# A change to a kernel

A Trainium2 kernel in raw Bass. Each change is traced through the code before it is run; then its result is given, and at the end why.

## The inputs

From the reference program:

~~~python
D_MODEL = 1024
BATCH = 1
SEQ = 2048
DEPTH = 1
RW_HEADS = 8
RW_HEAD_DIM = 64
RW_WIDTH = RW_HEADS * RW_HEAD_DIM
DECAY_LORA = 64
AAA_LORA = 64
GATE_LORA = 128
GN_EPS = 64e-5
NSA_HEADS = 8
NSA_KV_HEADS = 2
NSA_HEAD_DIM = 64
NSA_WIDTH = NSA_HEADS * NSA_HEAD_DIM
NSA_KV_WIDTH = NSA_KV_HEADS * NSA_HEAD_DIM
CMP_BLOCK = 32
CMP_STRIDE = 16
SEL_BLOCK = 64
N_SELECT = 8
WINDOW = 512
Q_BLOCK = 128
N_NSA_BRANCH = 3
FORCE_SCORE = 1e6
NEG_INF = -1e30
N_GROUPS = 4
EXPERTS_PER_GROUP = 8
N_EXPERTS = N_GROUPS * EXPERTS_PER_GROUP
TOP_K = 2
D_EXPERT = 512
ROW_BLOCK = 128
PLE_DIM = 256
NORM_EPS = 1e-6
RW_SIZES = (RW_WIDTH, RW_WIDTH, RW_WIDTH, DECAY_LORA, AAA_LORA, GATE_LORA)
REST_SIZES = (NSA_WIDTH, NSA_KV_WIDTH, NSA_KV_WIDTH, NSA_KV_WIDTH, NSA_KV_WIDTH,
              NSA_KV_WIDTH, NSA_KV_WIDTH, N_NSA_BRANCH * NSA_HEADS, D_MODEL, D_MODEL)
RW_IN = 3 * RW_WIDTH + DECAY_LORA + AAA_LORA + GATE_LORA
kernel_name = 'hybrid_rwkv7_nsa_hiermoe_block'
~~~

The reference program's inputs, by name, type and shape:

~~~text
x: float32 [1, 2048, 1024]
p: float32 [1, 1, 2048, 256]
g_mix: float32 [1, 1024]
w_in: float32 [1, 1024, 5144]
mu_shift: float32 [1, 1792]
rw_w0: float32 [1, 512]
rw_w2: float32 [1, 64, 512]
rw_a0: float32 [1, 512]
rw_a2: float32 [1, 64, 512]
rw_g2: float32 [1, 128, 512]
rw_k_k: float32 [1, 512]
rw_k_a: float32 [1, 512]
rw_r_k: float32 [1, 8, 64]
rw_ln_w: float32 [1, 512]
rw_ln_b: float32 [1, 512]
cmp_pos_k: float32 [1, 32, 64]
cmp_pos_v: float32 [1, 32, 64]
cmp_k_w1: float32 [1, 2048, 64]
cmp_k_w2: float32 [1, 64, 64]
cmp_v_w1: float32 [1, 2048, 64]
cmp_v_w2: float32 [1, 64, 64]
nsa_gate_b: float32 [1, 24]
w_up_rwkv: float32 [1, 512, 1024]
w_up_nsa: float32 [1, 512, 1024]
w_out: float32 [1, 1024, 1024]
g_ffn: float32 [1, 1024]
w_group: float32 [1, 1024, 4]
b_group: float32 [1, 4]
w_router: float32 [1, 1024, 32]
b_router: float32 [1, 32]
w_exp_gate_up: float32 [1, 32, 1024, 1024]
w_exp_down: float32 [1, 32, 512, 1024]
w_ple_proj: float32 [1, 256, 1024]
g_ple_norm: float32 [1, 1024]
g_ple_gate_in: float32 [1, 1024]
w_ple_gate: float32 [1, 1024, 1024]
g_final: float32 [1024]
~~~

## The kernel

This version passes the check below. Parts that the changes do not touch are left out, as marked.

~~~python
from contextlib import ExitStack
import math
import numpy as np
import concourse.bass as bass
from concourse import mybir
F32 = mybir.dt.float32
F32R = mybir.dt.float32r
I32 = mybir.dt.int32
ALU = mybir.AluOpType
ACT = mybir.ActivationFunctionType
AX = mybir.AxisListType
P = 128
D = 1024
S = 2048
DC = D // P
NT = S // P
# ... lines 17 to 23 left out
NSA_HEADS, KV_HEADS = 8, 2
Q_PER_KV = NSA_HEADS // KV_HEADS
# ... lines 26 to 33 left out
SLOPES = [2.0 ** (-8.0 * (h + 1) / NSA_HEADS) for h in range(NSA_HEADS)]
# ... lines 35 to 40 left out
class Chain:
# ... lines 42 to 53 left out
        self.before, self.per = self.n, per
        self.base, self.n = i * per + self.n, 0
    def end(self, trips):
        assert self.n == self.per, (self.n, self.per)
        self.base, self.n = 0, self.before + trips * self.per
class Stage:
    def __init__(self, nc, ctx, name):
        self.nc, self.ctx, self.name, self.numbers = nc, ctx, name, []
    def sb(self, name, shape, dt=F32):
        return self.ctx.enter_context(self.nc.sbuf_tensor(f"{self.name}_{name}", shape, dt))
    def ps(self, name, shape, dt=F32):
        return self.ctx.enter_context(self.nc.psum_tensor(f"{self.name}_{name}", shape, dt))
# ... lines 66 to 97 left out
def build_identity(pool, ident, seen):
    pool.memset(ident[:, :], 0.0).then_inc(seen, 1)
# ... lines 100 to 102 left out
CH = P
# ... lines 104 to 116 left out
class Fill:
    def __init__(self):
# ... lines 119 to 126 left out
        self.at = {job: n for n, job in enumerate(self.jobs)}
        for n, job in enumerate(self.jobs):
            table = self.turn_no if job[0] == "turn" else self.tile_no
# ... lines 130 to 140 left out
        at = self.first[lead]
# ... lines 142 to 145 left out
        for upto, goal in ((SLOTS * (QCH - 1) - 4, self.first[self.at[("cols", 1, N_RW)]]),
# ... lines 147 to 149 left out
            n, begin, done = upto - done, at, upto
            for s in range(n):
                end = begin + (goal - begin) * (s + 1) // n
# ... lines 153 to 163 left out
def stage_front(nc, A, Z, x_t, early):
    H = RW_HEADS
    F = Fill()
# ... lines 167 to 170 left out
    with ExitStack() as ctx:
        st = Stage(nc, ctx, "fr")
# ... lines 173 to 207 left out
        ident = st.sb("ident", [P, P])
# ... lines 209 to 238 left out
        flat = lambda t: t.rearrange("p h t -> p (h t)")
# ... lines 240 to 245 left out
        def width(j):
            return N_GATE if j == GATE_TILE else P
# ... lines 248 to 263 left out
        def _(sync):
            def load_w(m):
# ... lines 266 to 271 left out
                sync.dma_start(w_raw[:, m % 2, :, 0:width(j)], W[:, :, col:col + width(j)]).then_inc(w_in[m % 2], 16)
# ... lines 273 to 289 left out
            def ended(n, kind, q, j):
# ... lines 291 to 295 left out
                sync.dma_start(rows[:, q * QT:(q + 1) * QT], zs[0:width(j), m % ZS, :]).then_inc(z_out[m % ZS], 16)
# ... lines 297 to 435 left out
        def _(pe):
# ... lines 437 to 479 left out
            def mean(c):
                pe.wait_ge(o_ok, c + 1)
                pe.matmul(cb[:, 0, :], average[:, :], flat(o[:, c % 2, :, :]), start=True, stop=True).then_inc(mean_made, 1)
# ... lines 483 to 551 left out
            def chunk(c):
# ... lines 553 to 653 left out
                for i in range(PAIRS):
                    dst = [eb[s * HD:(s + 1) * HD, 0, i * HD:(i + 1) * HD] for s in range(2)]
# ... lines 656 to 663 left out
                for i in range(PAIRS):
                    dst = [xb[s * HD:(s + 1) * HD, 0, i * CH:(i + 1) * CH] for s in range(2)]
# ... lines 666 to 692 left out
        def _(act):
            a = Chain(act, acted)
            def high(m):
# ... lines 696 to 701 left out
                act.copy(w_h[:, m % 2, :, 0:cols_].bitcast(F32R), w_raw[:, m % 2, :, 0:cols_]).then_inc(wh_ok, 1)
            def square(q, t):
# ... lines 704 to 706 left out
                act.activation(junk[:, :], x_t[:, t, :], ACT.Square, accum_out=stat[:, 0, t:t + 1]).then_inc(squares, 1)
# ... lines 708 to 710 left out
            def ended(n, kind, q, j):
                act.wait_ge(filled, n + 1)
                if kind == "turn":
                    t, h = j // 2, j % 2
                    if q:
                        act.copy(x_t[:, t, 4 * h * P:4 * (h + 1) * P], fb[:, n % 2, :]).then_inc(turn_kept, 1)
                        return
                    act.copy(hT_h[:, 4 * h:4 * h + 4, t * P:(t + 1) * P].bitcast(F32R), by4(fb[:, n % 2, :])).then_inc(turn_h, 1)
# ... lines 719 to 722 left out
                if ROW_Q <= j * P < ROW_Q + NSA_W:
                    act.activation(zs[:, m % ZS, :], fb[:, n % 2, :], ACT.Copy, scale=q_scale[:, j - ROW_Q // P:j - ROW_Q // P + 1]).then_inc(tile_out, 1)
                else:
                    act.copy(zs[0:width(j), m % ZS, :], fb[0:width(j), n % 2, :]).then_inc(tile_out, 1)
# ... lines 727 to 732 left out
            def split(q, c):
# ... lines 734 to 739 left out
                act.copy(hT_h[:, c, :].rearrange("p (a t) -> p a t", a=QCH).bitcast(F32R), x_t[:, :, c * P:(c + 1) * P]).then_inc(split_h, 1)
# ... lines 741 to 745 left out
            def center_square(c):
# ... lines 747 to 749 left out
                act.activation(flat(tt[:, :, :]), flat(o[:, c % 2, :, :]), ACT.Square).then_inc(sqo_ok, 1)
            def decays(c):
# ... lines 752 to 760 left out
                for i in range(PAIRS):
                    ins = act.activation(aa[:, i, :], cb[:, 1, i * P:(i + 1) * P], ACT.Sigmoid, bias=par[:, A0, i:i + 1])
# ... lines 763 to 766 left out
                act.activation(flat(sq[:, :, :]), flat(kk[:, :, :]), ACT.Square).then_inc(sq_ok, 1)
            def gate(c):
# ... lines 769 to 771 left out
                act.copy(flat(go[:, c % 2, :, :]), cb[:, 0, :]).then_inc(go_ok, 1)
            def norm_roots(c, post):
# ... lines 774 to 779 left out
                if post >= 0:
                    ins = act.activation(nv[:, 1, :], cb[:, 1, CH:2 * CH], ACT.Sqrt, bias=eps[:, 0:1], scale=1.0 / HD)
                ins.then_inc(nv_ok, 1)
            def exps(c):
# ... lines 784 to 787 left out
                act.activation(flat(e2[:, :, :]), flat(cm[:, :, :]), ACT.Exp, scale=DECAY_SCALE)
                act.activation(flat(cm[:, :, :]), flat(cm[:, :, :]), ACT.Exp, scale=-DECAY_SCALE)
                act.activation(flat(el[:, :, :]), flat(sg[:, :, :]), ACT.Exp, scale=-DECAY_SCALE)
                if c >= 2:
                    act.wait_ge(s_ok, c)
                act.activation(dec[:, c % 2, :, :], dec_t[:, :, :], ACT.Exp, scale=-DECAY_SCALE).then_inc(ex_ok, 1)
# ... lines 794 to 814 left out
            def chunk(c):
# ... lines 816 to 818 left out
                for n, src in enumerate((xb[:, 0, :], xb[:, 1, :], eb[:, 0, :])):
                    act.wait_ge(turned, 3 * c + n + 1)
                    act.copy(flat(tok[:, n, :, :]), src).then_inc(tok_ok, 1)
# ... lines 822 to 833 left out
                for i, at in ((0, 0), (2, 0), (1, B32)):
                    act.copy(C64[quad(i), :, at:at + B32], by32(eb[quad(i), 1, 0:H * B32])).then_inc(c1_ok, 1)
# ... lines 836 to 839 left out
                for i in (1, 3):
                    act.copy(X2[quad(i), :, :], by32(xb[quad(i), 1, 0:H * B32])).then_inc(x2_ok, 1)
                slot()
                act.wait_ge(i2_made, c + 1)
                act.copy(C64[quad(1), :, 0:B32], by32(eb[quad(1), 1, 0:H * B32])).then_inc(c2_ok, 1)
# ... lines 845 to 849 left out
                act.copy(X3[half(1), :, :], by64(xb[half(1), 1, :])).then_inc(x3_ok, 1)
                slot()
                act.wait_ge(w_made, c + 1)
                act.copy(flat(Wt[:, :, :]), cb[:, 1, :]).then_inc(wt_ok, 1)
# ... lines 854 to 861 left out
                act.copy(flat(o[:, k, :, :]), xb[:, 0, :]).then_inc(o_ok, 1)
# ... lines 863 to 870 left out
            act.activation(nv[:, 1, :], cb[:, 1, CH:2 * CH], ACT.Sqrt, bias=eps[:, 0:1], scale=1.0 / HD).then_inc(nv_ok, 1)
        @block.vector
        def _(dve):
            v = Chain(dve, vec)
            wide = lambda t, n: t.rearrange("p (i o) -> p i o", o=1).to_broadcast([t.shape[0], t.shape[1], n])
            per = lambda n: wide(par[:, n, :], CH)
            def low(m):
# ... lines 878 to 880 left out
                cols_ = width(F.jobs[tile_at[m]][2])
# ... lines 882 to 920 left out
            def shift_2(c):
                v.link(dve.tensor_tensor(sh[:, :, :], sh[:, :, :], wide(mu[:, :], CH), ALU.mult))
# ... lines 923 to 927 left out
            def center(c):
                dve.wait_ge(mean_made, c + 1)
                dve.tensor_tensor(flat(o[:, c % 2, :, :]), flat(o[:, c % 2, :, :]), cb[:, 0, :], ALU.subtract).then_inc(cen_ok, 1)
            def cumulate(c):
                dve.wait_ge(lw_ok, c + 1)
                v.link(dve.tensor_tensor_scan(flat(cum[:, :, :]), flat(reset[:, :, :]), flat(sg[:, :, :]), 0.0, ALU.mult, ALU.add))
# ... lines 934 to 981 left out
            def bonus_out(c):
                dve.wait_ge(rk_made, c + 1)
                v.link(dve.tensor_tensor(flat(bonus[:, c % 2, :, :]), cb[:, 0, :], flat(sh[:, 8:12, :]), ALU.mult))
# ... lines 985 to 1045 left out
            def chunk(c):
# ... lines 1047 to 1051 left out
                for s in range(2):
                    own = slice(s * HD, (s + 1) * HD)
                    ins = dve.tensor_tensor(mid[own, :, own], state[own, :, :], wide(dec[own, k, 0, :], HD), ALU.mult)
# ... lines 1055 to 1077 left out
                dve.transpose(flat(D2[:, 1, :, :]), flat(D2[:, 0, :, :])).then_inc(d1_ok, 1)
# ... lines 1079 to 1112 left out
                dve.tensor_copy(flat(U[:, :, :]), cb[:, 0, :]).then_inc(u_ok, 1)
# ... lines 1114 to 1125 left out
                dve.tensor_tensor(state[:, :, :], state[:, :, :], wide(dec[:, k, 1, :], HD), ALU.mult).then_inc(s_ok, 1)
# ... lines 1127 to 1139 left out
            scale_keys(NCH + 1, NCH - 1)
            affine(NCH - 1)
            add_bonus(NCH - 1)
            gated(NCH - 1)
CMP_BLOCK, CMP_STRIDE, SEL_BLOCK, N_SELECT, WINDOW = 32, 16, 64, 8, 512
N_CMP = (S - CMP_BLOCK) // CMP_STRIDE + 1
N_SEL = S // SEL_BLOCK
# ... lines 1147 to 1152 stand in the diff
            "act": {"exp": 2.1, "exps": -8.15, "turn_p": -3.05, "out": -0.1, "back": 2.25, "turn_y": 5.25, "take": 1.95},
            "dve": {"mask": 0.1, "scores": -10.1, "inverse": -8.1, "select": 0.25, "totals": 1.2},
            "pool": {"normalise": -3.6, "add_heads": -2.9, "open": -0.15, "choose": 2.35, "bias": -2.7, "add": 2.7, "take_q": -0.05}}
    SHORT = {"pe": {"weigh": 2.35, "score": 0.7, "scores": -9.55, "turn_p": -4.3, "out": -0.65, "back": 2.3, "turn_y": 5.4},
             "act": {"exp": 1.7, "exps": -8.6, "turn_p": -4.35, "out": -0.55, "back": 2.4, "turn_y": 5.65, "take": 2.5},
             "dve": {"mask": 0.2, "scores": -10.05, "inverse": -8.5, "select": 2.4, "totals": -0.6},
             "pool": {"normalise": -7.35, "add_heads": -2.8, "open": -0.05, "choose": 3.85, "bias": -1.45, "add": 2.2, "take_q": 1.4}}
    SPREAD = {"first_from": 0, "first_to": -0.1, "second_from": -0.1, "second_to": 3.4, "local_from": 2.8, "local_to": -0.25, "short_local_from": -0.2, "short_local_share": 0.57, "short_after": 1.1, "short_before": 2.25}
    def __init__(self):
# ... lines 1162 to 1164 left out
        for n, (t, g) in enumerate(pairs):
# ... lines 1166 to 1168 left out
        self.at = {unit: u for u, unit in enumerate(self.units)}
        self.first, self.block = [], []
        for u, (t, g, b) in enumerate(self.units):
            self.first.append(len(self.block))
            if self.in_halves(u):
                for heads in ((0, 1), (2, 3)):
                    self.block += [(u, heads, tuple(range(kb, min(kb + 2, t + 1)))) for kb in range(0, t + 1, 2)]
            else:
                self.block += [(u, tuple(range(Q_PER_KV)), (kb,)) for kb in range(self.low(u), t + 1)]
        self.n = len(self.block)
        self.first.append(self.n)
        f = self.first
        self.small = self.at[WINDOW // P + 1, KV_HEADS - 1, SEL] + 1
        self.runs_at, self.run_end, self.begin, self.last = {}, [], [], []
        total = 0
# ... lines 1184 to 1193 stand in the diff
                    begin = max(begin, step if part else self.last[u - 1])
                for i, (h, at, wide) in enumerate(runs):
                    step = max(begin + i * max(end - begin, 1) / len(runs), self.taken(u, h, at, wide) - 1)
                    assert step < self.needed(u, h)
                    self.runs_at.setdefault(step, []).append((total, u, h, at, wide, at + wide == width))
                    if i == part == 0:
                        self.begin.append(step)
                    total += 1
            self.last.append(step)
            self.run_end.append(total)
        self.out_step = [0] * len(pairs)
        later = self.n + 2 * self.FRONTS_APART
        for n in reversed(range(len(pairs))):
            t, g = pairs[n]
            u = self.at[t, g, SEL]
            later = min(self.begin[u] - (self.TABLE_STEPS if self.reused(u) else 7 if t else 6), later - self.FRONTS_APART)
            self.out_step[n] = later
        self.out_step[0] = max(self.out_step[0], self.out_step[1] - self.FRONTS_APART)
        orders = {"pe": [], "act": [], "dve": [], "pool": []}
        cut = f[self.at[RUN // P - 1, 0, WIN]]
# ... lines 1214 to 1224 left out
        for n, (t, g) in enumerate(pairs):
# ... lines 1226 to 1236 left out
            put(max(self.begin[self.at[t, g, SEL]], out + 6), "bias", t, g, engines=("pool",))
            if g == 0 and t + 2 < NT:
                put(self.last[self.at[t + 2, 1, SEL]], "take_q", t, 0, engines=("pool",))
        for u, (t, g, b) in enumerate(self.units):
            put(f[u + 1], "back", t, 2 * g + b, engines=("pe", "act"))
            put(f[u + 1], "add", t, 2 * g + b, engines=("pool",))
            put(self.needed(u, Q_PER_KV - 1), "totals", t, 2 * g + b, engines=("dve",))
# ... lines 1244 to 1246 left out
        for step in sorted(self.runs_at):
# ... lines 1248 to 1257 left out
        for before, after in zip(pairs, pairs[1:]):
# ... lines 1259 to 1266 left out
    def y_home(self, t):
        return t % self.Y_RING if t >= RUN // P else (1, 4, 3, 2, 0, 1, 4, 3)[t]
# ... lines 1269 to 1271 left out
    def width(self, u):
        return (self.units[u][0] + 1 - self.low(u)) * P
    def home(self, u):
# ... lines 1275 to 1277 left out
        return 1 if b == SEL else 0, RUN * (u // 2 % 2) if b == SEL and t < RUN // P else 0
    def in_halves(self, u):
        t, _, b = self.units[u]
        return b == SEL and t >= RUN // P
    def half(self, u):
        return (self.units[u][0] + 2) // 2
    def needed(self, u, h):
        return self.first[u] + (h // 2 * self.half(u) if self.in_halves(u) else 0)
    def taken(self, u, h, at, wide):
        side, column = self.home(u)
        need = 0
        for v in range(u):
            other, start = self.home(v)
            end = min(column + at + wide, start + self.width(v))
            if other == side and max(column + at, start) < end:
                blocks = (end - start + P - 1) // P
                need = max(need, self.needed(v, h) + ((blocks + 1) // 2 if self.in_halves(v) else blocks))
        return need
    def table_free(self, u):
        column, ends = self.home(u)[1], [0]
        for v in range(u):
            start = self.home(v)[1]
            if self.units[v][2] == SEL and max(column, start) < min(column + self.width(u), start + self.width(v)):
                ends.append(self.run_end[v])
        return max(ends)
    def reused(self, u):
        return 4 <= u < len(self.units) and self.in_halves(u)
# ... lines 1305 to 1311 left out
    def place_of_runs(self, u):
# ... lines 1313 to 1320 left out
        if self.in_halves(u - 1):
            return f[u - 1] + spread["local_from"], f[u - 1] + self.half(u - 1) + spread["local_to"]
        if u > self.at[RUN // P, KV_HEADS - 1, SEL]:
# ... lines 1324 to 1329 left out
def stage_nsa(nc, A, Z, shared, early):
    G, R = KV_HEADS, Q_PER_KV
    outer = ExitStack()
    with outer:
        kp = Stage(nc, outer, "at")
        k_hi, k_lo = (kp.sb(n, [P, 2, G, S]) for n in ("k_hi", "k_lo"))
# ... lines 1336 to 1339 left out
        ident = kp.sb("ident", [P, P])
        KINDS = ((ROW_KW, ROW_VW), (ROW_KS, ROW_VS))
        F = Plan()
        WK = WINDOW + P
# ... lines 1344 to 1349 left out
        qf = take(QF * R * P).rearrange("p (k h t) -> p k h t", k=QF, h=R)
        t_cmp, keep_t, force_t = take(256), take(64), take(64)
        t_win, rows_ok = kp.sb("t_win", [P, WK]), kp.sb("rows_ok", [P, 1])
        overlap, pair = kp.sb("overlap", [P, N_SEL]), kp.sb("pair", [P, HD])
        q_raw = kp.sb("q_raw", [P, G, R, P])
        q_s = kp.sb("q_s", [P, 2, G, R, P])
        q_in, q_high, q_ok = (kp.lasting_sem(n, Z["whole"]) for n in ("q_in", "q_high", "q_ok"))
        qf_in = [kp.lasting_sem(f"qf_in{k}", Z["whole"]) for k in range(QF)]
        def q_rows(t, g):
            return Z["z"][ROW_Q + g * R * HD:ROW_Q + (g + 1) * R * HD, :].rearrange("(h d) s -> d h s", d=HD)[:, :, t * P:(t + 1) * P]
# ... lines 1360 to 1368 left out
        def split_q(pool, o):
# ... lines 1370 to 1374 left out
            pool.tensor_copy(whole(q_s, every).bitcast(F32R), raw(every)).then_inc(q_high, 1)
            pool.wait_ge(q_high, o + 1)
            pool.tensor_tensor(whole(q_s, rest).bitcast(F32R), raw(rest), whole(q_s, rest), ALU.subtract).then_inc(q_ok, 1)
            pool.wait_ge(q_ok, o + 1)
        with ExitStack() as ctx:
# ... lines 1380 to 1392 left out
            acc = st.ps("acc", [P, 2, 512])
            out = st.ps("out", [P, 512])
            tp = st.ps("tp", [P, 4, 512])
            gp = st.ps("gp", [P, NT * N_GATE])
# ... lines 1397 to 1432 left out
            def _(pool):
                build_identity(pool, ident, id_ok)
# ... lines 1435 to 1443 left out
                step(pool.iota(t_win[:, :], [[1, WK]], base=-WINDOW, channel_multiplier=-1, allow_small_or_imprecise_dtypes=True))
                masked(t_win[:, :], [[-1, WK]], WINDOW, 1, NEG)
                masked(t_win[:, :], [[1, WK]], -1, -1, NEG)
# ... lines 1447 to 1469 left out
            def _(pe):
                def turn_v(n):
# ... lines 1472 to 1474 left out
                    for t in range(4):
                        ins = pe.transpose(tp[:, n % 4, t * P:(t + 1) * P],
                                           v_raw[:, n // 4, (n % 4 * 4 + t) * P:(n % 4 * 4 + t + 1) * P], ident[:, :])
# ... lines 1478 to 1506 left out
                for t in range(NT):
                    ins = pe.transpose(gp[:, t * N_GATE:(t + 1) * N_GATE], g_raw[:, t * P:(t + 1) * P],
                                       ident[0:N_GATE, 0:N_GATE])
                ins.then_inc(g_made, 1)
            @block.scalar
            def _(act):
                def high(i):
                    br, g = i // G, i % G
                    act.wait_ge(in_k[i], 32)
                    act.copy(k_hi[:, br, g, :].bitcast(F32R), key_rows(i)).then_inc(k_high, 1)
# ... lines 1517 to 1522 left out
                for a in range(2):
                    act.copy(pos_p[:, a:a + 1], out[0:HD, POS + a:POS + a + 1]).then_inc(pos_ok, 1)
                def hidden(a):
                    act.wait_ge(hid_made, a + 1)
                    act.wait_ge(pos_ok, a + 1)
                    for g in range(G):
                        act.activation(hid[:, a, g, :], acc[0:HD, a, g * P:g * P + N_CMP], ACT.Gelu_apprx_tanh,
                                       bias=pos_p[:, a:a + 1]).then_inc(hid_ok, 1)
                def values(n):
                    act.wait_ge(turned, n + 1)
                    act.copy(v2[:, n // 4, n % 4 * 4:n % 4 * 4 + 4, :, 0:HD].bitcast(F32R),
# ... lines 1534 to 1548 left out
            def _(dve):
                def low(i):
                    br, g = i // G, i % G
                    dve.wait_ge(k_high, i + 1)
                    dve.tensor_tensor(k_lo[:, br, g, :].bitcast(F32R), key_rows(i), k_hi[:, br, g, :], ALU.subtract).then_inc(k_ok, 1)
# ... lines 1554 to 1575 left out
        with ExitStack() as ctx:
            st = Stage(nc, ctx, "aq")
            pc, pct = st.sb("pc", [P, R, P]), st.sb("pct", [P, R, P])
            cst = st.sb("cst", [P, 3, R])
            imp, heads_sum = st.sb("imp", [P, N_SEL]), st.sb("heads_sum", [P, P])
            SELS = 6
            sel = st.sb("sel", [P, SELS, N_SEL])
            top = st.sb("top", [P, 8])
            tg = st.sb("tg", [P, S])
            sc_even, sc_odd = st.sb("sc_even", [P, R, WK]), st.sb("sc_odd", [P, R, S])
            UR = 8
            least, total = st.sb("least", [P, UR, 2, R]), st.sb("total", [P, UR, R])
            weight = st.sb("weight", [P, R])
            PT = 3
# ... lines 1590 to 1596 stand in the diff
                st.sem(n) for n in ("s_made", "s_read", "exp_ok", "turned", "hi_ok", "lo_ok", "pv_made", "ot_ok"))
            misc_made, misc_read, cexp_ok, inv_ok, pc_ok, imp_ok, sel_ok, tg_ok, y_ok, vec = (
                st.sem(n) for n in ("misc_made", "misc_read", "cexp_ok", "inv_ok", "pc_ok", "imp_ok", "sel_ok",
                                    "tg_ok", "y_ok", "vec"))
            added, picked, opened, tot_ok, pool_vec = (st.sem(n) for n in ("added", "picked", "opened", "tot_ok", "pool_vec"))
            y_homes = [y[:, k, :, :, :] for k in range(Y)] + [
                t_sel[:, k * NSA_W:(k + 1) * NSA_W].rearrange("p (g h d) -> p g h d", g=G, h=R) for k in range(2)]
            y_of = lambda t: y_homes[F.y_home(t)]
            room_o = pct[:, :, :].rearrange("p h t -> p (h t)")[:, 0:R * HD + N_SEL]
            room_b = oT[:, :, :].rearrange("p h t -> p (h t)")[:, 0:R * HD]
            by_head = lambda a: a[:, 0:R * HD].rearrange("p (h d) -> p h d", h=R)
            wide_heads = lambda a: a.rearrange("p (h o) -> p h o", o=1).to_broadcast([P, R, HD])
            gate_of = lambda t, g, b: gates[:, t, 3 * R * g:3 * R * (g + 1)].rearrange("p (h b) -> p b h", b=3)[:, b, :]
            y_out = st.lasting_sem("y_out", Z["whole"])
            block = st.block()
            flat = lambda a: a.rearrange("p h t -> p (h t)")
            order = lambda t: NT - 1 - t
            front_no = lambda t, g: G * order(t) + g
            def sc_of(u):
                side, column = F.home(u)
                return (sc_even, sc_odd)[side][:, :, column:column + F.width(u)]
# ... lines 1618 to 1625 left out
            def _(pool):
# ... lines 1627 to 1637 left out
                def normalise(t, g):
                    f = front_no(t, g)
                    pool.wait_ge(inv_ok, f + 1)
                    pool.tensor_tensor(pc[:, :, 0:N_CMP], pc[:, :, 0:N_CMP],
                                       cst[:, 2, :].rearrange("p (h o) -> p h o", o=1).to_broadcast([P, R, N_CMP]),
                                       ALU.mult).then_inc(pc_ok, 1)
                def add_heads(t, g):
# ... lines 1645 to 1648 left out
                    for h in range(2, R):
                        pool.wait_ge(added, (R - 1) * f + h - 1)
                        pool.tensor_tensor(total_p, total_p, pct[0:N_CMP, h, :], ALU.add).then_inc(added, 1)
                pv = Chain(pool, pool_vec)
                def open_y(t, g):
# ... lines 1654 to 1657 left out
                    pv.link(pool.tensor_tensor(imp[:, :], room_o[:, R * HD:R * HD + N_SEL], keep_t[:, at], ALU.mult))
# ... lines 1659 to 1667 left out
                def choose(t, g):
# ... lines 1669 to 1672 left out
                    pool.tensor_scalar(sel[:, f % SELS, :], imp[:, :], HIGHEST, NEG, ALU.is_lt, ALU.mult).then_inc(sel_ok, 1)
                def add(t, j):
# ... lines 1675 to 1677 left out
                    pv.link(pool.tensor_tensor(weight[:, :], total[:, u % UR, :], gate_of(t, g, 1 if b == SEL else 2), ALU.mult))
# ... lines 1679 to 1685 left out
                def bias(t, g):
# ... lines 1687 to 1691 left out
                    if F.table_free(u):
                        pool.wait_ge(s_read, F.table_free(u))
# ... lines 1694 to 1700 left out
                for kind, t, g in F.pool:
# ... lines 1702 to 1711 left out
                    if kind == "bias":
                        bias(t, g)
# ... lines 1714 to 1716 left out
            def _(pe):
                def misc_free(n):
                    pe.wait_ge(misc_read, n)
                def event(kind, t, k):
                    n = F.misc[kind, t, k]
                    if kind == "scores":
# ... lines 1723 to 1725 left out
                        for h in range(R):
                            ins = pe.matmul(misc[:, h * P:h * P + N_CMP], qf[own, order(t) % QF, h, :], kcmp[own, 0:N_CMP], start=True, stop=True)
                    if kind == "turn_p":
                        pe.wait_ge(pc_ok, front_no(t, k) + 1)
                        misc_free(n)
                        for h in range(R):
                            ins = pe.transpose(misc[0:N_CMP, h * P:(h + 1) * P], pc[:, h, 0:N_CMP], ident[:, :])
                    if kind == "out":
                        misc_free(n)
                        pe.wait_ge(added, (R - 1) * (front_no(t, k) + 1))
                        pe.matmul(misc[:, R * HD:R * HD + N_SEL], heads_sum[0:N_CMP, :], overlap[0:N_CMP, :], start=True, stop=True)
                        for h in range(R):
                            ins = pe.matmul(misc[:, h * HD:(h + 1) * HD], pct[0:N_CMP, h, :], vcmp[0:N_CMP, k, :], start=True, stop=True)
                    if kind == "back":
                        pe.wait_ge(ot_ok, F.at[t, k // 2, k % 2] + 1)
                        misc_free(n)
                        for h in range(R):
                            ins = pe.matmul(misc[:, h * HD:(h + 1) * HD], oT[:, h, :], pair[:, :], start=True, stop=True)
                    if kind == "turn_y":
                        pe.wait_ge(y_ok, F.at[t, G - 1, SEL] + 1)
                        misc_free(n)
                        for c in range(NSA_W // P):
                            ins = pe.transpose(misc[:, c * P:(c + 1) * P], y_of(t)[:, c // 2, 2 * (c % 2):2 * (c % 2) + 2, :]
                                               .rearrange("p h d -> p (h d)"), ident[:, :])
                    ins.then_inc(misc_made, 1)
                def turn(n):
# ... lines 1752 to 1775 stand in the diff
                    t, g, b = F.units[u]
                    pe.wait_ge(lo_ok, n + 1)
                    if n == F.first[u] and u:
                        pe.wait_ge(ot_ok, u)
                    wide = len(heads) * P
                    for j, kb in enumerate(kbs):
                        for p in (p_hi, p_lo):
                            ins = pe.matmul(o_bank[:, heads[0] * P:heads[0] * P + wide], v2[:, b, kb, g, :].bitcast(F32R),
                                            flat(p[:, n % PT, :, :])[:, j * wide:(j + 1) * wide].bitcast(F32R),
                                            start=kb == F.low(u) and p is p_hi, stop=kb == t and p is p_lo)
# ... lines 1786 to 1796 left out
            def _(act):
                def event(kind, t, k):
                    f = front_no(t, k)
                    n = F.misc.get((kind, t, k))
                    if kind == "exps":
                        act.wait_ge(misc_read, F.misc["scores", t, k] + 1)
                        for h in range(R):
                            ins = act.activation(pc[:, h, 0:N_CMP], pc[:, h, 0:N_CMP], ACT.Exp, scale=-1.0,
                                                 bias=cst[:, 0, h:h + 1], accum_out=cst[:, 1, h:h + 1])
                        ins.then_inc(cexp_ok, 1)
                    if kind == "turn_p":
# ... lines 1808 to 1810 left out
                        act.copy(flat(pct[0:N_CMP, :, :]), misc[0:N_CMP, :]).then_inc(misc_read, 1)
                    if kind == "out":
                        act.wait_ge(misc_made, n + 1)
                        act.copy(room_o, misc[:, 0:R * HD + N_SEL]).then_inc(misc_read, 1)
                    if kind == "back":
                        act.wait_ge(misc_made, n + 1)
                        act.copy(room_b, misc[:, 0:R * HD]).then_inc(misc_read, 1)
                    if kind == "turn_y":
                        act.wait_ge(misc_made, n + 1)
                        if order(t):
                            act.wait_ge(y_out, 16 * order(t))
                        act.copy(flat(yT[:, :, :]), misc[:, :]).then_inc(misc_read, 1)
                        act.wait_ge(misc_read, n + 1)
                        act.dma_start(Z["yn"].rearrange("(c p) s -> p c s", p=P)[:, :, t * P:(t + 1) * P],
                                      yT[:, :, :]).then_inc(y_out, 16)
                def exp(i, u, h, at, wide):
# ... lines 1827 to 1839 stand in the diff
                        act.wait_ge(y_ok, u)
                    act.copy(flat(oT[:, :, :]), o_bank[:, :]).then_inc(ot_ok, 1)
                for kind, *what in F.act:
                    if kind == "hi":
                        high(*what)
                    elif kind == "exp":
                        exp(*what)
                    elif kind == "take":
# ... lines 1848 to 1852 left out
            def _(dve):
                v = Chain(dve, vec)
                def compressed_scores(n, t, g):
                    dve.wait_ge(misc_made, n + 1)
                    for h in range(R):
                        ins = dve.tensor_tensor_reduce(
                            out=pc[:, h, 0:N_CMP], in0=misc[:, h * P:h * P + N_CMP],
                            in1=t_cmp[:, P - t * (P // CMP_STRIDE):P - t * (P // CMP_STRIDE) + N_CMP],
                            scale=-SLOPES[g * R + h], scalar=HIGHEST, op0=ALU.add, op1=ALU.min, accum_out=cst[:, 0, h:h + 1])
# ... lines 1862 to 1869 left out
                def select(t, g):
                    dve.wait_ge(imp_ok, front_no(t, g) + 1)
                    v.link(dve.max(top[:, :], imp[:, :]))
                    dve.match_replace(imp[:, :], top[:, :], imp[:, :], HIGHEST).then_inc(picked, 1)
                def totals(t, j):
                    u = F.at[t, j // 2, j % 2]
                    dve.wait_ge(exp_ok, R * (u + 1))
                    dve.reciprocal(total[:, u % UR, :], total[:, u % UR, :]).then_inc(tot_ok, 1)
# ... lines 1878 to 1884 left out
                        select(t, k)
                    if kind == "totals":
                        totals(t, k)
                def mask(i, u, h, at, wide):
                    t, g, b = F.units[u]
                    dve.wait_ge(s_made, i + 1)
                    if b == SEL:
                        dve.wait_ge(tg_ok, front_no(t, g) + 1)
# ... lines 1893 to 1911 stand in the diff
                        low(*what)
                    elif kind == "mask":
                        mask(*what)
                    else:
                        event(kind, *what)
N_GROUPS, PER_GROUP = 4, 8
N_EXPERTS = N_GROUPS * PER_GROUP
# ... lines 1919 to 1922 left out
def stage_mix(nc, A, Z, keep):
    lg = keep["lg"]
    with ExitStack() as ctx:
        st = Stage(nc, ctx, "mx")
# ... lines 1927 to 1941 left out
        ident, stat = st.sb("ident", [P, P]), st.sb("stat", [P, 2, 4])
        ups, outs = st.ps("ups", [P, 2, 2, TW]), st.ps("outs", [P, TB, 2, 512])
        tp, lps = st.ps("tp", [P, 512]), st.ps("lps", [P, 512])
# ... lines 1945 to 2026 left out
        def _(pool):
            build_identity(pool, ident, id_ok)
# ... lines 2029 to 2038 left out
        def _(pe):
# ... lines 2040 to 2065 left out
            def turn(m, half):
                pe.wait_ge(xn_ok, m + 1)
                pe.wait_ge(ht_ok, 2 * m + half)
                for c in range(HALF):
                    ins = pe.transpose(tp[:, c * P:(c + 1) * P], xn[:, (half * HALF + c) * P:(half * HALF + c + 1) * P], ident[:, :])
# ... lines 2071 to 2105 left out
        def _(act):
            def up_highs(d):
                act.wait_ge(w_in[d % RAW], 32 * (d // RAW + 1))
                act.copy(up_h[:, :, :, column(d)].bitcast(F32R), up_slot(d)).then_inc(up_high, 1)
            def wo_highs(c):
                act.wait_ge(w_in[c % RAW], 32 * (DC // RAW) + 16 * (c // RAW + 1))
                act.copy(wo_h[:, c, :].bitcast(F32R), slots[c % RAW]).then_inc(wo_high, 1)
# ... lines 2113 to 2115 left out
            def square(m):
# ... lines 2117 to 2119 left out
                act.activation(xn[:, :], res[:, m % TB, :], ACT.Square, accum_out=stat[:, m % 2, 0:1]).then_inc(squares, 1)
# ... lines 2121 to 2123 left out
            def take_turned(m, half):
                act.wait_ge(turned, 2 * m + half + 1)
                act.wait_ge(l_made, m)
                act.copy(hT[:, half * HALF:(half + 1) * HALF, :].rearrange("p c t -> p (c t)"), tp[:, :]).then_inc(ht_ok, 1)
# ... lines 2128 to 2156 left out
        def _(dve):
# ... lines 2158 to 2192 left out
            def scale(m):
# ... lines 2194 to 2203 left out
            for b in range(N_BLOCKS):
# ... lines 2205 to 2207 left out
                for d in range(DC):
# ... lines 2209 to 2211 left out
                    if b:
                        if d == 1:
                            mean(second)
                        if d == 2:
                            take_logits(first)
                            scale(second)
# ... lines 2218 to 2229 left out
                scale(tile(b, 0))
# ... lines 2231 to 2234 left out
            scale(second)
            take_logits(second)
            dve.wait_ge(l_ok, NT)
def stage_route(nc, A, Z, keep, wx):
# ... lines 2239 to 2241 left out
    with ExitStack() as ctx:
        st = Stage(nc, ctx, "rt")
        E3 = [P, N_EXPERTS, NT]
        small = lambda n: st.sb(n, [P, NT, 1])
        gmax, gsum, g_at, m1, m2, at, ratio, total = (small(n) for n in ("gmax", "gsum", "g_at", "m1", "m2", "at", "ratio", "total"))
# ... lines 2247 to 2249 left out
        both, upto, base, prod, inner = (st.sb(n, E3) for n in ("both", "upto", "base", "prod", "inner"))
# ... lines 2251 to 2255 left out
        ident = wx["ident"]
# ... lines 2257 to 2261 left out
        pos, sums, listed = st.ps("pos", [P, 512]), st.ps("sums", [P, 512]), st.ps("listed", [P, 512])
# ... lines 2263 to 2274 left out
        def _(pool):
# ... lines 2276 to 2288 left out
            build_identity(pool, ident, id_ok)
# ... lines 2290 to 2295 left out
        def _(pe):
            pe.wait_ge(init, 6)
            pe.wait_ge(hots_ok, 1)
            flat = both[:, :, :].rearrange("p e t -> p (e t)")
            pe.matmul(sums[:, :], ones_m[:, :], flat, start=True, stop=True).then_inc(made, 1)
            pe.matmul(pos[:, :], behind[:, :], flat, start=True, stop=True).then_inc(made, 1)
# ... lines 2302 to 2309 left out
        def _(act):
# ... lines 2311 to 2315 left out
            for h in range(2):
                half = slice(h * DC // 2, (h + 1) * DC // 2)
                act.copy(gate_w[:, 0, half, :].bitcast(F32R), raw[:, 0, :].rearrange("p (c n) -> p c n", c=DC)[:, half, :]).then_inc(high_ok, 1)
        @block.vector
        def _(dve):
# ... lines 2321 to 2323 left out
            wide = lambda t, n: t.to_broadcast([P, NT, n])
# ... lines 2325 to 2332 left out
            groups = lg[:, :, 0:N_GROUPS]
# ... lines 2334 to 2365 left out
            flat = lambda t: t[:, :, :].rearrange("p e t -> p (e t)")
# ... lines 2367 to 2409 left out
def stage_experts(nc, A, Z, keep, wx, last):
    ends = keep["ends"]
    with ExitStack() as ctx:
        st = Stage(nc, ctx, "ex")
# ... lines 2414 to 2426 left out
        ident = wx["ident"]
# ... lines 2428 to 2556 left out
        def _(act):
            def high(i, k, p):
                act.wait_ge(raw_in[p], (2 * i + k + 1) * 16)
                for h in range(2):
                    half = slice(h * PART // 2, (h + 1) * PART // 2)
                    act.copy(part(p, k)[0][:, half].bitcast(F32R), raw[:, p, half]).then_inc(high_ok, 1)
            def x_high(b):
                act.copy(xT[:, 0, :, :].rearrange("p (b c) t -> p b (c t)", b=2).bitcast(F32R), tp[:, :, :]).then_inc(xh_ok, 1)
            def store_before(b):
                act.wait_ge(y_made, b + 1)
                act.wait_ge(y_out, b * 16)
                act.copy(y[:, :].rearrange("p (n c) -> p n c", n=2), yps[:, :, :]).then_inc(y_ok, 1)
                act.wait_ge(y_ok, b + 1)
                act.dma_start(Z["rows"][bass.ds(b * P, P), :], y[:, :]).then_inc(y_out, 16)
            def expert(i, k, after):
                def one(b, is_last):
# ... lines 2573 to 2585 left out
                    act.copy(hidT[:, 0, :, :].rearrange("p c t -> p (c t)").bitcast(F32R), tph[:, :]).then_inc(hh_ok, 1)
# ... lines 2587 to 2638 left out
def final_weights(last):
    flat = last["raw"][:, :, :].rearrange("p k n -> p (k n)")
# ... lines 2641 to 2644 left out
        st = Stage(nc, ctx, "mo")
# ... lines 2646 to 2660 left out
def stage_final(nc, A, Z, keep, last):
    out_row, weight = keep["out_row"], keep["weight"]
    with ExitStack() as ctx:
        st = Stage(nc, ctx, "fi")
# ... lines 2665 to 2679 left out
        total, mean, root, inv = (st.sb(n, [P, 2, 3]) for n in ("total", "mean", "root", "inv"))
        ident, warm = st.sb("ident", [P, P]), st.sb("warm", [P, 2])
# ... lines 2682 to 2790 left out
        def _(act):
            n_squares = [0]
            def square(src, dst, k, which, done):
                if n_squares[0]:
                    act.wait_ge(squares, n_squares[0])
                act.activation(dst, src, ACT.Square, accum_out=total[:, k, which:which + 1]).then_inc(squares, 1)
# ... lines 2797 to 2799 left out
            def high(c):
                if c < 0:
                    act.wait_ge(raw_in[2], 64)
                    act.copy(w_ph[:, :, :].bitcast(F32R), proj_raw).then_inc(wh_ok, 1)
                    return
                act.wait_ge(raw_in[c // (DC // 2)], 16)
                act.activation(w_gh[:, c, :].bitcast(F32R), gate_raw[:, c, :], ACT.Copy, scale=g_in[:, c:c + 1]).then_inc(wh_ok, 1)
# ... lines 2807 to 2814 left out
            def p_high(t):
# ... lines 2816 to 2818 left out
                act.copy(pT_h[:, :, :].rearrange("p c t -> p (c t)").bitcast(F32R), pps[:, 0:PLE]).then_inc(pth_ok, 1)
# ... lines 2820 to 2825 left out
            for t in SLOTS_:
# ... lines 2827 to 2834 left out
                if has(t + 1):
# ... lines 2836 to 2838 left out
                    act.copy(xT_h[:, (t + 1) % 2, :, :].rearrange("p (b c) t -> p b (c t)", b=2).bitcast(F32R), tp[:, :, :]).then_inc(xth_ok, 1)
# ... lines 2840 to 2848 left out
                if has(t + 2):
# ... lines 2850 to 2852 left out
                    act.activation(xn[:, :], x[:, (t + 2) % XB, :], ACT.Copy, scale=inv[:, k, MIX:MIX + 1]).then_inc(xn_ok, 1)
# ... lines 2854 to 2856 left out
        def _(dve):
# ... lines 2858 to 2865 left out
            dve.memset(total[:, :, :], 1.0).then_inc(clear, 1)
# ... lines 2867 to 2877 left out
            for t in SLOTS_:
# ... lines 2879 to 2915 left out
                dve.tensor_scalar(mean[:, k, :], total[:, k, :], 1.0 / D, NORM_EPS, ALU.mult, ALU.add).then_inc(mean_ok, 1)
# ... lines 2917 to 2966 left out
~~~

## The check

Each version is built for the chip and then run in the instruction-level simulator with its race detector on. The run must end, and the outputs must be finite and agree with the reference within bounds. A version can fail by a data race, a semaphore race, a deadlock, NaN or inf, wrong values, a read of memory that it has not written, or a refusal by the build. The simulator fills memory that was never written with NaN and refuses most reads of bytes that still belong to an earlier tile.

## Change 1, to the kernel above

~~~diff
--- before.py
+++ after.py
@@ -1147,6 +1147,7 @@
 HIGHEST = 3e38
 WIN, SEL = 0, 1
 RUN = 1024
+WIDE = 512
 class Plan:
     Y_RING, FRONTS_APART, TABLE_STEPS = 3, 7, 8
     LONG = {"pe": {"weigh": 2.35, "score": 0.3, "scores": -10.05, "turn_p": -3.25, "out": -0.25, "back": 2.45, "turn_y": 5.95},
@@ -1184,10 +1185,10 @@
         for u in range(len(self.units)):
             width, halves = self.width(u), self.in_halves(u)
             if halves:
-                runs = [(h, at, min(RUN, width - at)) for h in range(Q_PER_KV) for at in range(0, width, RUN)]
+                runs = [(h, at, min(WIDE, width - at)) for h in range(Q_PER_KV) for at in range(0, width, WIDE)]
                 groups = [runs[:len(runs) // 2], runs[len(runs) // 2:]]
             else:
-                groups = [[(h, at, min(RUN, width - at)) for at in range(0, width, RUN) for h in range(Q_PER_KV)]]
+                groups = [[(h, at, min(WIDE, width - at)) for h in range(Q_PER_KV) for at in range(0, width, WIDE)]]
             for part, runs in enumerate(groups):
                 begin, end = self.place_of_half(u, part) if halves else self.place_of_runs(u)
                 if u:
@@ -1590,7 +1591,7 @@
             p_hi, p_lo = st.sb("p_hi", [P, PT, R, P]), st.sb("p_lo", [P, PT, R, P])
             oT = st.sb("oT", [P, R, P])
             y, yT = st.sb("y", [P, Y, G, R, HD]), st.sb("yT", [P, NSA_W // P, P])
-            s_bank, t_bank = st.ps("s_bank", [P, 2, RUN]), st.ps("t_bank", [P, 2, 512])
+            s_bank, t_bank = st.ps("s_bank", [P, 3, WIDE]), st.ps("t_bank", [P, 3, 512])
             o_bank, misc = st.ps("o_bank", [P, 512]), st.ps("misc", [P, 512])
             tabs = st.sem("tabs")
             s_made, s_read, exp_ok, turned, hi_ok, lo_ok, pv_made, ot_ok = (
@@ -1752,24 +1753,21 @@
                     u, heads, kbs = F.block[n]
                     if n == F.needed(u, heads[0]):
                         pe.wait_ge(exp_ok, R * u + heads[-1] + 1)
-                    if n >= 2:
-                        pe.wait_ge(lo_ok, n - 1)
+                    if n >= 3:
+                        pe.wait_ge(lo_ok, n - 2)
                     for i, (kb, h) in enumerate((kb, h) for kb in kbs for h in heads):
                         at = (kb - F.low(u)) * P
-                        ins = pe.transpose(t_bank[:, n % 2, i * P:(i + 1) * P], sc_of(u)[:, h, at:at + P], ident[:, :])
+                        ins = pe.transpose(t_bank[:, n % 3, i * P:(i + 1) * P], sc_of(u)[:, h, at:at + P], ident[:, :])
                     ins.then_inc(turned, 1)
                 def score(i, u, h, at, wide):
                     t, g, b = F.units[u]
                     pe.wait_ge(q_ok, order(t) + 1)
-                    if i >= 2:
-                        pe.wait_ge(s_read, i - 1)
+                    if i >= 3:
+                        pe.wait_ge(s_read, i - 2)
                     key = F.low(u) * P + at
-                    for c in range(0, wide, 512):
-                        size = min(512, wide - c)
-                        dst = s_bank[:, i % 2, c:c + size]
-                        for n, k in enumerate((k_hi, k_lo)):
-                            ins = pe.matmul(dst, q_s[:, t % 2, g, h, :].bitcast(F32R),
-                                            k[:, b, g, key + c:key + c + size].bitcast(F32R), start=n == 0, stop=n == 1)
+                    for n, k in enumerate((k_hi, k_lo)):
+                        ins = pe.matmul(s_bank[:, i % 3, 0:wide], q_s[:, t % 2, g, h, :].bitcast(F32R),
+                                        k[:, b, g, key:key + wide].bitcast(F32R), start=n == 0, stop=n == 1)
                     ins.then_inc(s_made, 1)
                 def weigh(n):
                     u, heads, kbs = F.block[n]
@@ -1827,13 +1825,13 @@
                     act.wait_ge(s_read, i + 1)
                     sc, size = sc_of(u), at + wide
                     act.activation(sc[:, h, 0:size], sc[:, h, 0:size], ACT.Exp, scale=-1.0,
-                                   bias=least[:, u % UR, 1 if at else 0, h:h + 1], accum_out=total[:, u % UR, h:h + 1]).then_inc(exp_ok, 1)
+                                   bias=least[:, u % UR, at // WIDE % 2, h:h + 1], accum_out=total[:, u % UR, h:h + 1]).then_inc(exp_ok, 1)
                 def high(n):
                     act.wait_ge(turned, n + 1)
                     if n >= PT:
                         act.wait_ge(pv_made, n - PT + 1)
                     own = slice(0, F.columns(n))
-                    act.copy(flat(p_hi[:, n % PT, :, :])[:, own].bitcast(F32R), t_bank[:, n % 2, own]).then_inc(hi_ok, 1)
+                    act.copy(flat(p_hi[:, n % PT, :, :])[:, own].bitcast(F32R), t_bank[:, n % 3, own]).then_inc(hi_ok, 1)
                 def take_out(u):
                     act.wait_ge(pv_made, F.first[u + 1])
                     if u:
@@ -1893,19 +1891,20 @@
                         column = F.home(u)[1] + at
                         table = tg[:, column:column + wide]
                     else:
-                        table = t_win[:, WK - wide:WK]
+                        start = WK - F.width(u) + at
+                        table = t_win[:, start:start + wide]
                     if F.taken(u, h, at, wide):
                         dve.wait_ge(turned, F.taken(u, h, at, wide))
-                    slot = least[:, u % UR, 1 if at else 0, h:h + 1]
+                    slot = least[:, u % UR, at // WIDE % 2, h:h + 1]
                     if at:
-                        dve.wait_ge(s_read, i if F.in_halves(u) else i - R + 1)
+                        dve.wait_ge(s_read, i)
                     dve.tensor_tensor_reduce(out=sc_of(u)[:, h, at:at + wide], in0=s_bank[:, i % 2, 0:wide], in1=table,
-                                             scale=-SLOPES[g * R + h], scalar=least[:, u % UR, 0, h:h + 1] if at else HIGHEST,
+                                             scale=-SLOPES[g * R + h], scalar=least[:, u % UR, (at // WIDE + 1) % 2, h:h + 1] if at else HIGHEST,
                                              op0=ALU.add, op1=ALU.min, accum_out=slot).then_inc(s_read, 1)
                 def low(n):
                     dve.wait_ge(hi_ok, n + 1)
                     own = slice(0, F.columns(n))
-                    dve.tensor_tensor(flat(p_lo[:, n % PT, :, :])[:, own].bitcast(F32R), t_bank[:, n % 2, own],
+                    dve.tensor_tensor(flat(p_lo[:, n % PT, :, :])[:, own].bitcast(F32R), t_bank[:, n % 3, own],
                                       flat(p_hi[:, n % PT, :, :])[:, own], ALU.subtract).then_inc(lo_ok, 1)
                 for kind, *what in F.dve:
                     if kind == "lo":
~~~

### Trace

1. Hunks in order.
 - `WIDE = 512` is added.
 - `runs` is cut in pieces of 512 instead of 1024, and the short branch is now head-major.
 - `s_bank` becomes [P, 3, 512] and `t_bank` [P, 3, 512].
 - `turn` uses `n % 3` and waits `lo_ok >= n - 2`.
 - `score` uses `i % 3`, waits `s_read >= i - 2`, and issues one matmul pair per run.
 - `exp` takes its bias from `at // WIDE % 2`.
 - `high` reads `t_bank[:, n % 3]`.
 - `mask` has a new window start, new `least` slots and a wait of `s_read >= i`. Its `in0` line is context and still reads `s_bank[:, i % 2, 0:wide]`.
 - `low` reads `t_bank[:, n % 3]`.

2. PSUM space. Before: `s_bank` 2 x 1024 x 4 = 8192 bytes (4 banks), `t_bank` 2 banks, `o_bank` and `misc` 1 each, 8 in all. After: `s_bank` 3 x 2048 = 6144 bytes (3 banks), `t_bank` 3, plus 2, again 8. The Trainium skill, on the PSUM page, gives 8 banks of 2 KiB per partition, so this fits exactly. Each slot of `s_bank` is one bank, and a matmul of at most 512 fp32 columns stays in it.

3. Run lists. Units begin at t = 15, by `order(t) = NT - 1 - t`. A full window has width 640, giving (h0, 0, 512), (h0, 512, 128), (h1, 0, 512), (h1, 512, 128), and so on. A width of 2048 in halves gives 16 runs, split 8 and 8, so heads 0 and 1 fall in the first group and 2 and 3 in the second. The last element of a run tuple is true once per head, so `exp_ok` still gains R per unit and in head order. `R * u + heads[-1] + 1` in `turn` stays right. The schedule assertion `step < self.needed(u, h)` depends on spread lines that are left out, so no finding follows from it.

4. Does the running minimum chain hold? For width 2048: at 0 writes slot 0 with scalar HIGHEST; at 512 writes slot 1 and reads `(1 + 1) % 2` = 0; at 1024 writes slot 0 and reads 1; at 1536 writes slot 1 and reads 0. The preceding run in the list is now always the same head's, with number i - 1, and its completion makes `s_read` equal to i. The wait `s_read >= i` covers that read after write on VectorE. `exp` uses the slot of its last `at`, the final minimum. This closes for long, middle and last pieces.

5. Window table. For width 640, `start` is 0 at `at` 0 and 512 at `at` 512, ending at 640 = `WK`. For width 128, `start` is 512 and the end 640. For width 384 it is 256 to 640. All are in bounds and match the old right-aligned table.

6. `t_bank` rotation. `turn(3)` overwrites bank 0 after `lo_ok >= 1`, so after `low(0)` has read it. `low(0)` itself waited `hi_ok >= 1`, so `high(0)` has read it too. `turn(4)` waits `lo_ok >= 2` and takes bank 1. A later n = 100 takes bank 1 with `lo_ok >= 98`, the completion of block 97, also in bank 1. Writer and both readers use `n % 3`. `p_hi` and `p_lo` remain guarded by `pv_made` with PT = 3. This rotation is consistent.

7. `s_bank` rotation, same test. The writer:
 `pe.matmul(s_bank[:, i % 3, 0:wide], ...)`, with `if i >= 3: pe.wait_ge(s_read, i - 2)`.
 The reader: `dve.wait_ge(s_made, i + 1)`, then `in0=s_bank[:, i % 2, 0:wide]`.
 By run:
 - i = 0: writes 0, reads 0.
 - i = 1: writes 1, reads 1.
 - i = 2: writes 2, reads 0.
 - i = 3: writes 0, reads 1.
 - i = 4: writes 1, reads 0.
 - i = 5: writes 2, reads 1.
 The two indices agree only for i % 6 in {0, 1}. Does some view rename the slots for the reader? The line names `s_bank` directly, so no.

8. What orders the mismatched accesses? At i = 3 TensorE writes bank slot 0 after `s_read >= 1`, met once run 0 is masked. The mask of run 2 reads slot 0 columns 0 to 511 and waits only `s_made >= 3`, which run 2's matmul meets. Completing that mask makes `s_read` 3, but the writer of run 3 asks only for 1. `q_ok` does not depend on the mask. So the write of run 3 (columns 0 to 127) and the read of run 2 (columns 0 to 511) touch the same bytes with no wait in either direction. They may also overlap in time on one bank and all quadrants, which the Trainium skill's PSUM page calls a `PSUM_COLLISION` error.

9. Could an intervening PE instruction order the pair by accident? The TensorE order comes from `F.pe`, built in lines left out, so one pair alone might be covered by some event. The pattern recurs. At i = 8 the mask reads slot 0, and run 9 writes slot 0 after `s_read >= 7`. At i = 3 the mask reads slot 1, while run 4, writing slot 1, waits `s_read >= 2`; mask 3 would bring 4. With up to eight runs issued close together per long group and hundreds overall, a chance wait at every such pair is implausible.

10. Does another failure come before? Masks 2 and 3 read slot 0 (512 columns written by run 0) and slot 1 (128 columns written by run 1). Mask 4 reads 512 columns of slot 0, mask 5 128 of slot 1. These early reads meet no unwritten bytes. No wait became unreachable: each `s_read` and `s_made` goal counts earlier runs only, so the semaphore loop stays live.

11. Values: even if the timing were benign, mask 2 would give head 1 the scores of head 0, so attention output would also be wrong, finite or not. That shows only at the final comparison, whereas the unordered pair appears from runs 2 and 3 of the first unit.

12. Forecast: the version is expected to fail. The mask's `i % 2` against the matmul's `i % 3` leaves the VectorE read and a TensorE write in one bank unordered, which the race detector should report first. Wrong values rank second, behind the race. A build refusal from the hidden schedule is a remote third.

Verdict before the run: it fails with a data race (chance of passing: 2 in 100).

### Result

The version failed with a data race.

~~~text
PsumBankConflict: PSUM bank conflict (core 0): PE WRITE(aq_s_bank) and the earlier DVE READ(aq_s_bank) both use PSUM bank 0, partitions 0-31, and nothing orders them: the earlier instruction is DVE instruction #1209 and engine PE is only synchronized with DVE instructions through #1206.
Prior Instruction I-28129 : DVE TENSOR_TENSOR_REDUCE_ADD_MIN wait:S[aq_s_made]>=3 out=[dt.float32@aq_sc_even_set+640:[[2560, 128], [1, 512]], dt.float32@aq_least_set+1:[[64, 128], [1, 1]]] in=[dt.float32@aq_s_bank_set:[[1536, 128], [1, 512]], dt.float32@at_t_win_set:[[640, 128], [1, 512]], 300000000000000000000000000000000000000, -0.25] isa_opcode=174 verify=True op_name=TENSOR_TENSOR_REDUCE_ADD_MIN rd1_en=True subdim=0 shape=CustomDveShape.TTSS imm2=0.0 row=1 perf_max=0 stateful=False 
Current Instruction I-18529 :  PE Matmult wait:S[aq_s_read]>=1 out=[dt.float32@aq_s_bank_set:[[1536, 128], [1, 128]]] in=[dt.float32r@at_k_hi_set+1920:[[8192, 128], [1, 128]], dt.float32r@at_q_s_set+1152:[[2048, 128], [1, 128]]] start_tensor_calc=True stop_tensor_calc=False tile_size=(128, 128) tile_position=(0, 0) 
~~~

## Trying a fix

Step 8 found this fault: the DVE read waiting `aq_s_made` >= 3 is mask 2, the PE write waiting `aq_s_read` >= 1 is run 3; both take slot 0. The unchanged `i % 2` in `mask` must become `i % 3`. No other printed access keeps the old modulus.

~~~diff
--- before.py
+++ after.py
@@ -1899,5 +1899,5 @@
                     if at:
                         dve.wait_ge(s_read, i)
-                    dve.tensor_tensor_reduce(out=sc_of(u)[:, h, at:at + wide], in0=s_bank[:, i % 2, 0:wide], in1=table,
+                    dve.tensor_tensor_reduce(out=sc_of(u)[:, h, at:at + wide], in0=s_bank[:, i % 3, 0:wide], in1=table,
                                              scale=-SLOPES[g * R + h], scalar=least[:, u % UR, (at // WIDE + 1) % 2, h:h + 1] if at else HIGHEST,
                                              op0=ALU.add, op1=ALU.min, accum_out=slot).then_inc(s_read, 1)
~~~

Mask i now reads the slot that run i filled, and run i + 3 rewrites it only after `s_read >= i + 1`, the completion of that mask. Three slots remain three banks, so space is unchanged. The remaining risk is a second fault that the race hid: a deadlock from the left-out order of the more numerous runs, or wrong values in later units. The minimum chain and window slices check out, so a pass is likely. Chance of passing: 89 in 100.

The patched version deadlocked.

~~~text
DeadlockException: Deadlock detected!
simulate(): machine quiescent with 16 timeline(s) still parked — deadlock:
  Core 0: PE waits for DVE, DVE waits for PE.
  The program has branches, so an instruction said to be still to come may never run.
  Core 0: PE is stuck at I-18597 (Matmult, kernel.py:1769): aq_s_read (Sem232) is 9 and must be >= 10. DVE I-41282 (ISA, kernel.py:1901) would add 1, but come
~~~

### A second try, on top of the first

The first fault is gone; a deadlock that it hid now shows. PE waits at line 1769, in `score`, for `aq_s_read` >= 10, so `i` is 12; the value is 9. The message is cut, so DVE's own wait is not printed. Likely unit 1 is a second full window in unit 0's columns: `taken` gives 4 at `at` 0 and 5 at 512. Head-major runs 8, 9, 10, 11, 12 then get steps 3, 4, 3, 4, 3, and `sorted(self.runs_at)` issues 8, 10, 12 before 9. Score 12 needs a tenth mask; mask 10, likely DVE's stop, needs `s_made` >= 11 after ten scores. The head-major `groups` line exposed this. Steps must never fall within a group; clamping in `step` also covers the halves, unlike restoring the old loop order.

~~~diff
--- before.py
+++ after.py
@@ -1195,5 +1195,5 @@
                     begin = max(begin, step if part else self.last[u - 1])
                 for i, (h, at, wide) in enumerate(runs):
-                    step = max(begin + i * max(end - begin, 1) / len(runs), self.taken(u, h, at, wide) - 1)
+                    step = max(step if i else begin, begin + i * max(end - begin, 1) / len(runs), self.taken(u, h, at, wide) - 1)
                     assert step < self.needed(u, h)
                     self.runs_at.setdefault(step, []).append((total, u, h, at, wide, at + wide == width))
~~~

Runs are now issued in number order, so the counts in `score`, `mask` and `exp` name the right runs. A group's heads share one `needed` value, and its last run already had the largest step, so the assertion and `self.last` should see the same maximum. The new risk is crowding: runs 9 to 15 likely fall in step 4, and the left-out order may hold another cycle. A pass is more likely than not. Chance of passing: 82 in 100.

The patched version passed the check.

The run confirms both repairs together in the simulator; the patched version was not run on a chip. It does not confirm the unit order or steps 3 and 4, which are guesses at left-out lines. Nor is it shown that a group's last run already had the largest step, since a later piece can overlap fewer earlier units in `taken`. The assertion compares every step of a group with one value, so the clamp cannot break it within a group. The clamp cures the deadlock, giving up an earlier start for a later head's first piece. The first try's "the completion of that mask" fails where masks are issued out of number order. No printed place needs more mending.

## Why change 1 failed

For the race, the writer's wait `s_read >= i - 2` counts the masks up to i - 3, so it protects the slot only if neither mask i - 2 nor mask i - 1 reads it; the reader's `i % 2` broke this. Before the change both used `i % 2`, with `s_read >= i - 1`.

The second fault has its own rule: `s_made` and `s_read` count completions, so a wait for i + 1 completions covers run i only if that run is among the first i + 1 issued, which holds for every run only in number order. Runs are numbered by `total` but issued by step, and `taken` can make the step fall from one head's last piece to the next head's first. Before the change, units outside the halves had a width of at most 1024, one run per head, so no later piece of one head came before the next head there. The clamp keeps the steps of each group from falling.

The race is in the code and its message. That the deadlock came from the issue order is inferred, since its message is cut and the lines that build the order are left out; the count of 9 fits it, and adding the clamp alone ended the deadlock. A chip would be harmed by the first fault as well (not run): the Trainium skill's PSUM page makes overlapping TensorE and VectorE access to one bank and quadrant a `PSUM_COLLISION`, and the wrong slot gives wrong scores even without overlap.

The trace in hindsight. The forecast of a data race was right, by the real cause, and steps 7 and 8 decided it. Step 9's doubt, whether some other wait orders the pair, is settled by the message for this pair. Step 3 left the schedule assertion open because its lines are left out; the version was built and simulated, so the assertion held.

Step 10's "No wait became unreachable" is false: with only the index mended, the version deadlocked on `s_read`. That step took earlier runs to be issued earlier, but `runs_at` is read in step order. Step 4's "its completion makes `s_read` equal to i" holds only in number order, which the change did not secure. The patched version restores it with `step if i else begin`. The wrong values of step 11 were never reported, because the race came first.

To carry over. When a ring of slots changes its slot count, compare the modulus in every writer and every reader, context lines included, and check that the writer's wait covers the run that last read that slot. When work is cut or ordered anew, check also that the pieces are issued in an order that fits the numbers in the waits.
